# A change to a kernel

A Trainium2 kernel in Tile. Each change is traced through the code before it is run; then its result is given, and at the end why.

## The inputs

From the reference program:

~~~python
D_MODEL = 1024
BATCH = 1
SEQ = 512
DEPTH = 1
PLE_DIM = 256
POOL_WIDTH = D_MODEL // 2
POOL_GROUPS = 4
POOL_GROUP_DIM = POOL_WIDTH // POOL_GROUPS
POOL_WINDOWS = (2, 4, 8, 16)
SB_HEAD_DIM = 64
SB_HEADS = (D_MODEL // 2) // SB_HEAD_DIM
SB_WIDTH = SB_HEADS * SB_HEAD_DIM
Q_BLOCK = 128
N_BRANCHES = 2
OFF_Q = POOL_WIDTH
OFF_K = OFF_Q + SB_WIDTH
OFF_V = OFF_K + SB_WIDTH
OFF_GATE = OFF_V + SB_WIDTH
IN_WIDTH = OFF_GATE + N_BRANCHES * D_MODEL
N_GROUPS = 4
EXPERTS_PER_GROUP = 8
TOP_K_IN_GROUP = 2
D_EXPERT = D_MODEL // 2
LN_EPS = 1e-5
DEEPNORM_ALPHA = (2.0 * DEPTH) ** 0.25
DEEPNORM_BETA = (8.0 * DEPTH) ** -0.25
kernel_name = "hybrid_pool_stickbreak_hmoe_deepnorm"
_drawn_inputs = setup_inputs
def setup_inputs(seed: int = 0) -> dict:
    key = jax.random.key(seed)
    ks = jax.random.split(key, 24)
    L, D = DEPTH, D_MODEL
    def nrm(k, shape, scale):
        return jax.random.normal(k, shape, jnp.float32) * scale
    col_scale = jnp.concatenate([
        jnp.ones((POOL_WIDTH + 2 * SB_WIDTH,), jnp.float32),
        jnp.full((SB_WIDTH,), DEEPNORM_BETA, jnp.float32),
        jnp.ones((N_BRANCHES * D,), jnp.float32)])
    return {
        "x": nrm(ks[0], (BATCH, SEQ, D), 1.0),
        "p": nrm(ks[1], (DEPTH, BATCH, SEQ, PLE_DIM), 1.0),
        "w_in": nrm(ks[2], (L, D, IN_WIDTH), D ** -0.5) * col_scale,
        "w_pool": nrm(ks[3], (L, POOL_GROUPS, POOL_GROUP_DIM, POOL_GROUP_DIM), POOL_GROUP_DIM ** -0.5),
        "pool_scale": 1.0 + nrm(ks[4], (L, POOL_WIDTH), 0.1),
        "w_pu": nrm(ks[5], (L, POOL_WIDTH, D), DEEPNORM_BETA * POOL_WIDTH ** -0.5),
        "w_au": nrm(ks[6], (L, SB_WIDTH, D), DEEPNORM_BETA * SB_WIDTH ** -0.5),
        "w_o": nrm(ks[7], (L, D, D), DEEPNORM_BETA * D ** -0.5),
        "ln1_g": 1.0 + nrm(ks[8], (L, D), 0.02),
        "ln1_b": nrm(ks[9], (L, D), 0.02),
        "w_rg": nrm(ks[10], (L, D, N_GROUPS), D ** -0.5),
        "b_rg": nrm(ks[11], (L, N_GROUPS), 0.01),
        "w_re": nrm(ks[12], (L, N_GROUPS, D, EXPERTS_PER_GROUP), D ** -0.5),
        "b_re": nrm(ks[13], (L, N_GROUPS, EXPERTS_PER_GROUP), 0.01),
        "w_eg": nrm(ks[14], (L, N_GROUPS, EXPERTS_PER_GROUP, D, D_EXPERT), DEEPNORM_BETA * D ** -0.5),
        "w_eu": nrm(ks[15], (L, N_GROUPS, EXPERTS_PER_GROUP, D, D_EXPERT), DEEPNORM_BETA * D ** -0.5),
        "w_ed": nrm(ks[16], (L, N_GROUPS, EXPERTS_PER_GROUP, D_EXPERT, D), DEEPNORM_BETA * D_EXPERT ** -0.5),
        "w_pg": nrm(ks[17], (L, D, D), D ** -0.5),
        "w_pp": nrm(ks[18], (L, PLE_DIM, D), DEEPNORM_BETA * PLE_DIM ** -0.5),
        "ln2_g": 1.0 + nrm(ks[19], (L, D), 0.02),
        "ln2_b": nrm(ks[20], (L, D), 0.02),
    }
def setup_inputs(seed=0):
    import zlib
    import numpy as np
    out = dict(_drawn_inputs(seed))
    spreads = {}
    factors = {'pool_scale': 4.084,
     'ln1_g': 2.983,
     'ln1_b': 2.861,
     'b_rg': 29.469,
     'b_re': 23.484,
     'ln2_g': 8.039,
     'ln2_b': 8.368}
    for name, (base, spread) in spreads.items():
        noise = np.random.default_rng([zlib.crc32(name.encode()), seed]).standard_normal(out[name].shape)
        drawn = base * np.exp(spread * noise) if base else spread * noise
        out[name] = jnp.asarray(drawn.astype(out[name].dtype))
    for name, factor in factors.items():
        out[name] = (out[name] * factor).astype(out[name].dtype)
    return out
~~~

## The kernel

This version passes the check below. Parts that the changes do not touch are left out, as marked.

~~~python
import math
from contextlib import ExitStack
import numpy as np
import concourse.bass as bass
import concourse.tile as tile
from concourse import mybir
from concourse.bass import ds
from concourse._compat import with_exitstack
F32 = mybir.dt.float32
F32R = mybir.dt.float32r
U32 = mybir.dt.uint32
I32 = mybir.dt.int32
AF = mybir.ActivationFunctionType
OP = mybir.AluOpType
AX = mybir.AxisListType
NOSYNC = mybir.DependencyInfo(mybir.DependencyClass.NoSync, mybir.DependencyReason.DATA)
S, D = 512, 1024
NT = S // 128
KD = D // 128
HEADS, DH = 8, 64
WINDOWS = (2, 4, 8, 16)
E, FE = 32, 512
LAG = 3
FIXED, BIG, CAP = 3, 13, 64
KINDS = ("pm" "pp" "qqq" "pppp" "m")
ALPHA = 2.0 ** 0.25
EPS = 1e-5
@with_exitstack
def layer_kernel(ctx: ExitStack, tc: tile.TileContext, x, p, w_in, w_pool, pool_scale, w_pu, w_au,
# ... lines 30 to 35 left out
    def rows_bcast(ap, n):
        return bass.AP(tensor=ap.tensor, offset=ap.offset, ap=[[0, 128], [1, n]])
    cst = ctx.enter_context(tc.tile_pool(name="cst", bufs=1))
    big = ctx.enter_context(tc.tile_pool(name="big", bufs=8, side="right"))
    ps = ctx.enter_context(tc.tile_pool(name="ps", bufs=1, space=bass.MemoryType.PSUM))
    def s8(shape, dt, name):
        return big.tile(shape, dt, name=name, tag="s8")
    def mm(name="mm"):
        return ps.tile([128, 512], F32, name=name, tag="mm", bufs=4)
    def zz(name="zz"):
        return ps.tile([128, 512], F32, name=name, tag="zz", bufs=2)
    def tt(name="tt"):
        return ps.tile([128, 512], F32, name=name, tag="tt", bufs=2)
    ident = cst.tile([128, 128], F32, name="ident")
    ones = cst.tile([128, 128], F32R, name="ones")
    strict = cst.tile([128, 128], F32R, name="strict")
    onef = ones.bitcast(F32)
    nc.vector.memset(onef, 1.0)
    nc.gpsimd.affine_select(ident, onef, pattern=[[1, 128]], compare_op=OP.is_equal, fill=0.0,
                            base=0, channel_multiplier=-1)
    nc.gpsimd.affine_select(strict, onef, pattern=[[1, 128]], compare_op=OP.is_gt, fill=0.0,
                            base=0, channel_multiplier=-1)
    iota_e = cst.tile([128, E], F32, name="iota_e")
    nc.gpsimd.iota(iota_e, pattern=[[1, E]], base=0, channel_multiplier=0,
                   allow_small_or_imprecise_dtypes=True)
    iota_c = cst.tile([128, CAP], F32, name="iota_c")
    nc.gpsimd.iota(iota_c, pattern=[[1, CAP]], base=1, channel_multiplier=0,
                   allow_small_or_imprecise_dtypes=True)
    ecol = cst.tile([128, 1], F32, name="ecol")
    nc.gpsimd.iota(ecol, pattern=[[0, 1]], base=0, channel_multiplier=1, allow_small_or_imprecise_dtypes=True)
    mhalf = cst.tile([128, 1], F32, name="mhalf")
    nc.vector.memset(mhalf, -0.5)
    rcnt = cst.tile([128, 16], F32, name="rcnt")
# ... lines 69 to 71 left out
    wst_cm = tc.tile_pool(name="wst", bufs=2, side="right")
    wst = wst_cm.__enter__()
    att_cm = tc.tile_pool(name="att", bufs=1)
# ... lines 75 to 87 left out
    def wload(i):
        if i < len(wlist):
            src, a, b = wlist[i]
            wraw[i] = wst.tile([128, a, b], F32, name="wraw")
            nc.sync.dma_start(wraw[i], src)
    def wparts(i):
        if i < len(wlist):
            _, a, b = wlist[i]
            if i < len(wlist) - 1:
                hi, lo = (wst.tile([128, a, b], F32R, name=n) for n in ("whi", "wlo"))
            else:
                hi, lo = (res.tile([128, a, b], F32R, name=n, tag="x1", bufs=4) for n in ("whi", "wlo"))
# ... lines 100 to 108 left out
    def wnext():
        i = wpos[0]
        wpos[0] += 1
        wload(i + 2)
        wparts(i + 1)
        return wsplit.pop(i)
    def mm3(o, lh, ll, rh, rl, start, stop):
        nc.tensor.matmul(o, lh, rh, start=start, stop=False)
        nc.tensor.matmul(o, lh, rl, start=False, stop=False)
        nc.tensor.matmul(o, ll, rh, start=False, stop=stop)
    def warm(n):
        o = tt("warm_ps")
        for _ in range(n):
            nc.tensor.matmul(o[:, :128], ident, ident, start=True, stop=True)
    xth = [s8([128, 4, S], F32R, f"xth{i}") for i in range(2)]
    xtl = [s8([128, 4, S], F32R, f"xtl{i}") for i in range(2)]
    xrs = [att.tile([128, 2, D], F32, name="xr", tag="at", bufs=2) for _ in range(2)]
    def turn_x(tb, halves=(0, 1)):
        xr = xrs[tb // 2][:, tb % 2]
        for h in halves:
            pt = tt("xT_ps")
            for k in range(4):
                nc.tensor.transpose(pt[:, k * 128:(k + 1) * 128],
                                    xr[:, (4 * h + k) * 128:(4 * h + k + 1) * 128], ident)
            dst = xth[h][:, :, tb * 128:(tb + 1) * 128]
            src = pt.rearrange("p (k t) -> p k t", k=4)
            nc.scalar.activation(dst, src, AF.Copy)
            nc.vector.tensor_sub(xtl[h][:, :, tb * 128:(tb + 1) * 128], src, dst.bitcast(F32))
    def proj_block(o, hi, lo, c):
        for k in range(KD):
            mm3(o, hi[:, k, c * 128:(c + 1) * 128], lo[:, k, c * 128:(c + 1) * 128],
                xth[k // 4][:, k % 4, :], xtl[k // 4][:, k % 4, :], k == 0, k == KD - 1)
    LOW, HIGH = slice(0, DH), slice(DH, 128)
    qhl, khh, klo = [None] * HEADS, [None] * HEADS, [None] * 4
    def qk_tile(name, tag):
        wide = tag in ("u", "s0", "s1")
        bufs = {"qk": 10, "u": 2, "pooled": 2}.get(tag, 1)
        t = att.tile([128, 16 + S if wide else S], F32R, name=name, tag=tag, bufs=bufs)
        return t[:, :S]
    def proj_qk(half):
        hi, lo = wnext()
# ... lines 150 to 160 left out
        hi, lo = wnext()
# ... lines 162 to 174 left out
    v = att.tile([128, NT, 512], F32, name="v")
# ... lines 176 to 178 left out
    def att_front(h, tb):
# ... lines 180 to 185 left out
        l = att.tile([128, S], F32, name="l", bufs=2)
        sp = att.tile([128, S], F32, name="sp", bufs=4)
# ... lines 188 to 201 left out
    def att_back(h, tb, a):
        n = (tb + 1) * 128
        hp = h // 2
        if tb == 0:
            at_t[h] = att.tile([128, NT, S], F32, name="at", bufs=2)
        pt = tt("aT_ps")
# ... lines 208 to 219 left out
        hi = att.tile([128, S], F32R, name="aoh", tag="qk", bufs=10)
        lo = att.tile([128, S], F32R, name="aol", tag="qk", bufs=10)
# ... lines 222 to 225 left out
    def proj_gates():
        for c2 in range(8):
            hi, lo = wnext()
            if c2 % 2 == 0:
                g = s8([128, 4, S], F32, "gate")
                gates.append(g)
            for c in range(2):
                o = mm()
                proj_block(o, hi, lo, c)
                nc.scalar.activation(g[:, (c2 % 2) * 2 + c], o, AF.Copy)
                yield
    poh, pol = [None] * 4, [None] * 4
    def pool_mix():
        wp = att.tile([128, 4, 128], F32, name="wp")
        nc.sync.dma_start(wp, w_pool[0].rearrange("g c d -> c g d"))
        psc = att.tile([128, 4], F32, name="psc")
        nc.sync.dma_start(psc, pool_scale[0].rearrange("(g c) -> c g", c=128))
        pooled = {}
        def window(g, u):
            w = WINDOWS[g]
            cur, step, n = u, 1, 0
            while step < w:
                nxt = att.tile([128, 16 + S], F32, name=f"s{n % 2}", bufs=1)
# ... lines 249 to 252 left out
            m = att.tile([128, S], F32, name="pooled", bufs=2)
# ... lines 254 to 258 left out
        def mix(g):
            o = mm()
            nc.tensor.matmul(o, wp[:, g], pooled[g], start=True, stop=True)
            hi = att.tile([128, S], F32R, name="poh", bufs=4)
            lo = att.tile([128, S], F32R, name="pol", bufs=4)
            nc.scalar.activation(hi, o, AF.Copy, scale=psc[:, g:g + 1])
            nc.vector.scalar_tensor_tensor(lo, o, psc[:, g:g + 1], hi.bitcast(F32), op0=OP.mult, op1=OP.subtract)
            poh[g], pol[g] = hi, lo
        for g in range(4):
# ... lines 268 to 271 left out
            u = att.tile([128, 16 + S], F32, name="u", bufs=2)
# ... lines 273 to 282 left out
        for _ in range(4):
# ... lines 284 to 289 left out
        for _ in range(3):
# ... lines 291 to 294 left out
    ov = [mm() for _ in range(NT)]
    def proj_v(tb, kk, parts, ks=range(4)):
        ts = slice(tb * 128, (tb + 1) * 128)
        for k in ks:
            mm3(ov[tb], xth[kk][:, k, ts], xtl[kk][:, k, ts], parts[0][:, k], parts[1][:, k],
                kk == 0 and k == 0, kk == 1 and k == 3)
    with tc.manual_schedule():
        wraw[0] = wst.tile([128, 4, 512], F32, name="wraw")
        first = [wst.tile([128, 4, 512], F32R, name=n) for n in ("whi", "wlo")]
# ... lines 304 to 307 left out
        for tb in range(1, NT):
# ... lines 309 to 313 left out
        for k, eng in zip(range(4), (nc.vector, nc.gpsimd, nc.vector, nc.gpsimd)):
# ... lines 315 to 322 left out
        for tb in range(NT):
# ... lines 324 to 329 left out
        parts = wnext()
        for tb in range(NT):
            proj_v(tb, 1, parts)
            nc.scalar.activation(v[:, tb], ov[tb], AF.Copy)
    for _ in proj_qk(0):
# ... lines 335 to 346 left out
    for _ in f:
        pass
    merged = [s8([128, 2, KD, 128], F32R, "merged") for _ in range(NT)]
    for half in range(2):
        for br, (w, ah, al) in enumerate(((wpu, poh, pol), (wau, aoh, aol))):
            hi, lo = wnext()
            for c in range(4):
                g = gates[2 * br + half][:, c]
                sg = nc.scalar.activation(g, g, AF.Sigmoid)
                for le in last_exp[-8:]:
                    tc.add_manual_dep(sg.ins, le.ins.name, NOSYNC, reason="activation tables")
# ... lines 358 to 370 left out
    res = ctx.enter_context(tc.tile_pool(name="res", bufs=1))
    x1, acc = {}, {}
    def new_acc(b):
        t = res.tile([128, 2, D], F32, name="acc", bufs=2)
        for i in range(2):
            acc[b + i] = t[:, i]
    for b in (0, 2):
        new_acc(b)
    slp = ctx.enter_context(tc.tile_pool(name="slp", bufs=1))
    lnt_cm = tc.tile_pool(name="lnt", bufs=1)
    lnt = lnt_cm.__enter__()
    xtp_cm = tc.tile_pool(name="xtp", bufs=2)
    more_cm = tc.tile_pool(name="more", bufs=2, side="right")
    xtp = xtp_cm.__enter__()
    for tb in range(NT):
        nc.sync.dma_start(acc[tb], x2[tb * 128:(tb + 1) * 128])
    gb1 = s8([128, 2, D], F32, "gb1")
    gq, bq = (slp.tile([128, KD], F32, name=n) for n in ("gq", "bq"))
# ... lines 389 to 391 left out
    wrr = lnt.tile([128, KD, 36], F32, name="wrr")
# ... lines 393 to 395 left out
    rbias = lnt.tile([128, 36], F32, name="rbias")
    nc.sync.dma_start(rbias[:, :4], rows_bcast(b_rg, 4))
    nc.sync.dma_start(rbias[:, 4:], rows_bcast(b_re, E))
    gcol = lnt.tile([128, KD], F32, name="gcol")
    bcol = lnt.tile([128, KD], F32, name="bcol")
# ... lines 401 to 425 left out
    NU = len(units)
# ... lines 427 to 435 left out
    def expert(u, i):
        by_rank, r = [(g[0], g[1] + k) for g in units[u] for k in range(g[2])][i]
        if not by_rank:
            return r
        if (u, i) not in numbers:
            numbers[u, i] = nc.values_load(order[0:1, r:r + 1], engines=(mybir.EngineType.SP,), min_val=0, max_val=E - 1,
                                           skip_runtime_bounds_check_because="an expert's number")
        return numbers[u, i]
    def source(i):
        w, (u, n), ks = elist[i][:3]
        return w[ds(expert(u, n), 1)].rearrange("e p k f -> (e p) k f")[:, ks]
    FIRST = [(0, "s8"), (1, "s8"), (2, "s8"), (4, "wraw"), (5, "whi"), (6, "wlo"), (8, "wraw"), (9, "s8"), (10, "s8"),
# ... lines 448 to 451 left out
    def load_chunk(i, tag):
# ... lines 453 to 456 left out
        else:
            pool = more if tag == "more" else res if tag == "acc" else wst
            ew[i] = pool.tile([128, a, b], F32, name="ew", tag=tag, bufs=2)
# ... lines 460 to 465 left out
    def eload_first(n):
        while len(ew) < n:
            load_chunk(*FIRST[len(ew)])
    free, done, kept, keep = [], [0], [0], [0]
    def eload_past(n):
        while done[0] < n:
            tag = room_of[done[0]]
            done[0] += 1
            if tag == "s8" and kept[0] < keep[0]:
                kept[0] += 1
            elif tag != "acc":
                free.append(tag)
        while free and len(ew) < len(elist):
            load_chunk(sequence[len(ew)], free.pop(0))
    def give_back():
        free.extend(["s8"] * kept[0])
        kept[0] = keep[0] = 0
        eload_past(done[0])
    def norm_scale(pool, st):
        mv = pool.tile([128, 2], F32, name="mv", bufs=2)
        rs = pool.tile([128, 2], F32, name="rs", bufs=2)
        nc.vector.bn_aggr(mv, st)
        nc.vector.tensor_scalar(rs[:, :1], mv[:, 1:2], EPS, None, op0=OP.add)
        nc.gpsimd.tensor_tensor(rs[:, :1], rs[:, :1], mhalf, op=OP.pow)
        return rs, mv
    posm = cst.tile([128, NT, E], F32, name="posm")
    comb = cst.tile([128, NT, E], F32, name="comb")
    msk = cst.tile([128, NT, E], F32R, name="msk")
    ranked = {}
    order = cst.tile([128, E], I32, name="order")
    room = cst.tile([128, E], F32, name="room")
    x1T, lts = {}, {}
    def split_transpose(dst, src, between=None):
        for h in range(2):
            pt = tt("x1T_ps")
            for k in range(4):
                nc.tensor.transpose(pt[:, k * 128:(k + 1) * 128],
                                    src[:, (4 * h + k) * 128:(4 * h + k + 1) * 128], ident)
            pt = pt.rearrange("p (k t) -> p k t", k=4)
            nc.scalar.activation(dst[:, 0, 4 * h:4 * h + 4], pt, AF.Copy)
            nc.vector.tensor_sub(dst[:, 1, 4 * h:4 * h + 4], pt, dst[:, 0, 4 * h:4 * h + 4].bitcast(F32))
            if between and not h:
                between()
    def turn(tb, between=None):
        x1T[tb] = xtp.tile([128, 2, KD, 128], F32R, name="x1T")
        split_transpose(x1T[tb], acc[tb], between)
    def route(tb):
        lp = zz("lg_ps")
        for k in range(KD):
            if k == KD - 1:
                for kl in range(KD):
                    nc.tensor.matmul(lp[:36, :128], wr2[:, kl, :36], x1T[tb][:, 1, kl], start=False, stop=False)
            nc.tensor.matmul(lp[:72, :128], wr2[:, k], x1T[tb][:, 0, k], start=k == 0, stop=k == KD - 1)
        lt = (cst, lnt)[tb % 2].tile([72, 128], F32, name="lt")
        nc.scalar.activation(lt, lp[:72, :128], AF.Copy)
        lts[tb] = lt
    def fold_logits(o, tb):
        nc.tensor.matmul(o[:, tb % 2 * 40:tb % 2 * 40 + 40], lts[tb], fold[:72], start=True, stop=True)
    def t4(n, name, dt=F32):
        return lnt.tile([128, NT, n], dt, name=name)
    def bc(ap, shape):
        return ap.to_broadcast(shape)
    lg, gm, m8 = t4(40, "lg"), t4(8, "gm"), t4(8, "m8")
    sel = lnt.tile([128, NT, E], F32, name="sel", tag="wrr")
    oh = lnt.tile([128, 2, NT, E], F32, name="oh")
    oh1, oh2 = oh[:, 0], oh[:, 1]
    gi, i8, gif, e12, pen = t4(8, "gi", U32), t4(8, "i8", U32), t4(1, "gif"), t4(2, "e12"), t4(4, "pen")
    def choose(lp, b):
        n = slice(b, b + 2)
        nc.vector.tensor_add(lg[:, n], lp[:, :80].rearrange("p (b c) -> p b c", b=2), bc(lbias[:, None], [128, 2, 40]))
        for tb in range(b, b + 2):
            nc.vector.max(gm[:, tb], lg[:, tb, :8])
        for tb in range(b, b + 2):
            nc.vector.max_index(gi[:, tb], gm[:, tb], lg[:, tb, :8])
        nc.vector.tensor_copy(gif[:, n], gi[:, n, :1])
        nc.vector.tensor_tensor(pen[:, n], bc(iota_e[:, None, :4], [128, 2, 4]), bc(gif[:, n], [128, 2, 4]),
                                op=OP.not_equal)
        nc.vector.scalar_tensor_tensor(sel[:, n].rearrange("p b (g e) -> p b g e", g=4),
                                       bc(pen[:, n, :, None], [128, 2, 4, 8]), -1.0e30,
                                       lg[:, n, 8:].rearrange("p b (g e) -> p b g e", g=4), op0=OP.mult, op1=OP.add)
        for tb in range(b, b + 2):
            nc.vector.max(m8[:, tb], sel[:, tb])
        for tb in range(b, b + 2):
            nc.vector.max_index(i8[:, tb], m8[:, tb], sel[:, tb])
        nc.vector.tensor_copy(e12[:, n], i8[:, n, :2])
        io = bc(iota_e[:, None, :], [128, 2, E])
        nc.vector.tensor_tensor(oh1[:, n], io, bc(e12[:, n, :1], [128, 2, E]), op=OP.is_equal)
        nc.vector.tensor_tensor(oh2[:, n], io, bc(e12[:, n, 1:], [128, 2, E]), op=OP.is_equal)
        nc.vector.tensor_add(msk[:, n], oh1[:, n], oh2[:, n])
    def place(b):
        pp = zz("pos_ps")
        n = slice(b, b + 2)
        nc.tensor.matmul(pp[:, :2 * E], strict, msk[:, n].rearrange("p b e -> p (b e)"), start=True, stop=False)
        for tb in range(b):
            nc.tensor.matmul(pp[:, :2 * E], ones, bc(msk[:, tb:tb + 1], [128, 2, E]), start=False, stop=False)
        nc.tensor.matmul(pp[:, E:2 * E], ones, msk[:, b], start=False, stop=True)
        nc.vector.scalar_tensor_tensor(posm[:, n].rearrange("p b e -> p (b e)"), pp[:, :2 * E], 1.0,
                                       msk[:, n].rearrange("p b e -> p (b e)").bitcast(F32), op0=OP.add, op1=OP.mult)
    def count_tokens():
        ct = zz("ct_ps")
        for tb in range(NT):
            nc.tensor.matmul(ct[:, :E], ones, msk[:, tb], start=tb == 0, stop=tb == NT - 1)
        key, own = (lnt.tile([128, E], F32, name=n, tag=t) for n, t in (("key", "rbias"), ("own", "lbias")))
        kcol, rcol = (lnt.tile([128, 1], F32, name=n, tag=t) for n, t in (("kcol", "pen"), ("rcol", "e12")))
        nc.vector.scalar_tensor_tensor(key, ct[:, :E], float(E), iota_e, op0=OP.mult, op1=OP.subtract)
        nc.vector.tensor_scalar(key[:, :FIXED], key[:, :FIXED], -1.0e5, None, op0=OP.add)
        nc.vector.tensor_mul(own[:E], key[:E], ident[:E, :E])
        nc.vector.tensor_reduce(kcol[:E], own[:E], axis=AX.X, op=OP.add)
        nc.vector.tensor_scalar(own[:E], key[:E], kcol[:E], None, op0=OP.is_gt)
        nc.vector.tensor_reduce(rcol[:E], own[:E], axis=AX.X, op=OP.add)
        nc.vector.tensor_scalar(key[:E], iota_e[:E], rcol[:E], None, op0=OP.is_equal)
        return ct, key, rcol
    def rank(ct, at, rcol):
        o = zz("rk_ps")
        nc.tensor.matmul(o[:, :E], ecol[:E].to_broadcast([E, 128]), at[:E], start=True, stop=True)
        nc.tensor.matmul(o[:, E:2 * E], rcol[:E].to_broadcast([E, 128]), ident[:E, :E], start=True, stop=True)
        nc.vector.tensor_copy(order, o[:, :E])
        rk, over = (lnt.tile([128, E], F32, name=n, tag=t) for n, t in (("rk", "fold"), ("over", "i8")))
        nc.vector.tensor_copy(rk, o[:, E:2 * E])
        nc.vector.tensor_scalar(room, rk, BIG - 0.5, float(CAP // 2), op0=OP.is_lt, op1=OP.mult)
        nc.vector.tensor_scalar(over, rk, E - FIXED - 0.5, float(CAP // 2), op0=OP.is_gt, op1=OP.mult)
        nc.vector.scalar_tensor_tensor(room, room, float(CAP // 2), over, op0=OP.add, op1=OP.add)
        nc.vector.tensor_sub(over, ct[:, :E], room)
        countf = lnt.tile([128, 1], F32, name="countf")
        nc.vector.tensor_reduce(countf, over, axis=AX.X, op=OP.max)
        nc.vector.tensor_scalar(countf, countf, 0.0, None, op0=OP.max)
        nc.vector.tensor_copy(count, countf)
        return rk
    def weigh():
        dd, sp = (lnt.tile([128, NT, 5], F32, name=n, tag=t) for n, t in (("dd", "gi"), ("sgp", "stats")))
        sm, rc, gp = t4(5, "sgm"), t4(4, "rc"), t4(1, "gp")
        nc.vector.tensor_sub(dd[:, :, :4], lg[:, :, :4], bc(gm[:, :, :1], [128, NT, 4]))
        nc.vector.tensor_sub(dd[:, :, 4:], m8[:, :, 0:1], m8[:, :, 1:2])
        nc.scalar.activation(sp, dd, AF.Sigmoid)
        nc.scalar.activation(sm, dd, AF.Sigmoid, scale=-1.0)
        nc.vector.reciprocal(rc, sm[:, :, :4])
        nc.vector.tensor_mul(rc, sp[:, :, :4], rc)
        nc.vector.tensor_reduce(gp.rearrange("p b o -> p (b o)"), rc, axis=AX.X, op=OP.add)
        nc.vector.reciprocal(gp, gp)
        w2 = lnt.tile([128, 2, NT, 1], F32, name="w2")
        nc.vector.tensor_mul(w2[:, 0], sp[:, :, 4:], gp)
        nc.vector.tensor_mul(w2[:, 1], sm[:, :, 4:], gp)
        full = [128, 2, NT, E]
        t = lnt.tile(full, F32, name="by_two", tag="G")
        nc.vector.tensor_mul(t, oh, bc(w2, full))
        nc.vector.tensor_add(comb, t[:, 0], t[:, 1])
        return w2
    def relabel(rk, w2):
        full = [128, 2, NT, E]
        t, u = (lnt.tile(full, F32, name=n) for n in ("by_rank", "by_slot"))
        r2, s2 = (lnt.tile([128, 2, NT, 1], F32, name=n) for n in ("r2", "s2"))
        nc.vector.tensor_mul(t, oh, bc(rk[:, None, None, :], full))
        nc.vector.tensor_reduce(r2.rearrange("p i b o -> p (i b o)"), t.rearrange("p i b e -> p (i b) e"), axis=AX.X,
                                op=OP.add)
        nc.vector.tensor_mul(u, oh, bc(posm[:, None], full))
        nc.vector.tensor_reduce(s2.rearrange("p i b o -> p (i b o)"), u.rearrange("p i b e -> p (i b) e"), axis=AX.X,
                                op=OP.add)
        nc.vector.tensor_tensor(t, bc(iota_e[:, None, None, :], full), bc(r2, full), op=OP.is_equal)
        for x in (s2, w2):
            v = cst.tile([128, NT, E], F32, name="ranked", tag="lt" if x is w2 else "msk")
            nc.vector.tensor_mul(u, t, bc(x, full))
            nc.vector.tensor_add(v, u[:, 0], u[:, 1])
            ranked[x is w2] = v
    count = cst.tile([128, 1], I32, name="count")
    stats = lnt.tile([128, NT, 2, 6], F32, name="stats")
    def out_proj(tb, half, o, parts, ks=range(KD)):
        for k in ks:
            hi, lo = parts[k // 4]
            mm3(o[tb], merged[tb][:, 0, k], merged[tb][:, 1, k], hi[:, k % 4], lo[:, k % 4], k == 0, k == KD - 1)
    def residual(tb, half, o):
        cs = slice(half * 512, (half + 1) * 512)
        nc.vector.scalar_tensor_tensor(acc[tb][:, cs], acc[tb][:, cs], ALPHA, o[tb], op0=OP.mult, op1=OP.add)
        nc.vector.bn_stats(stats[:, tb, half], acc[tb][:, cs])
    scales = {}
    halves = (slice(0, 512), slice(512, 1024))
    def moments(tb):
        scales[tb] = norm_scale(lnt, stats[:, tb])
    def shift(tb):
        rs, mv = scales[tb]
        nc.vector.tensor_scalar(rs[:, 1:], mv[:, :1], rs[:, :1], -1.0, op0=OP.mult, op1=OP.mult)
    def normalise(tb):
        rs, _ = scales[tb]
        for cs in halves:
            nc.scalar.activation(acc[tb][:, cs], acc[tb][:, cs], AF.Identity, scale=rs[:, :1], bias=rs[:, 1:])
    def turned(t, h):
        return t.rearrange("p (k m) -> p m k", k=KD)[:, 64 * h:64 * h + 64]
    def keep_high(tb, hs=(0, 1)):
        if 0 in hs:
            x1[tb] = res.tile([128, 2, D], F32R, name="x1", bufs=4)
        for h in hs:
            nc.scalar.activation(turned(x1[tb][:, 0], h), acc[tb][:, halves[h]].rearrange("p (m k) -> p m k", k=KD), AF.Copy)
    def keep_low(tb, h, eng):
        eng.tensor_sub(turned(x1[tb][:, 1], h), acc[tb][:, halves[h]].rearrange("p (m k) -> p m k", k=KD),
                       turned(x1[tb][:, 0], h).bitcast(F32))
    o = [mm() for _ in range(NT)]
    parts = [wnext() for _ in range(2)]
    eload_first(3)
    for kk in range(2):
        for tb in range(NT):
            out_proj(tb, 0, o, parts, range(4 * kk, 4 * kk + 4))
    for tb in range(NT):
        residual(tb, 0, o)
    ob = tt("rb_ps")
    for k in range(KD):
        nc.tensor.matmul(ob[:, :36], bcol[:, k:k + 1].to_broadcast([128, 128]), wrr[:, k], start=k == 0,
                         stop=k == KD - 1)
    lbias = lnt.tile([128, 40], F32, name="lbias")
    nc.vector.memset(lbias, -3.0e38)
    nc.vector.tensor_add(lbias[:, :4], rbias[:, :4], ob[:, :4])
    nc.vector.tensor_add(lbias[:, 8:], rbias[:, 4:], ob[:, 4:36])
    nc.vector.tensor_mul(wrr, wrr, gcol[:, :, None].to_broadcast([128, KD, 36]))
    wr2 = lnt.tile([128, KD, 72], F32R, name="wr2")
    nc.scalar.activation(wr2[:, :, :36], wrr, AF.Copy)
    nc.vector.tensor_sub(wr2[:, :, 36:], wrr, wr2[:, :, :36].bitcast(F32))
    fold = lnt.tile([128, 40], F32, name="fold")
    nc.vector.memset(fold, 0.0)
    nc.vector.tensor_add(fold[:, :4], ident[:, :4], ident[:, 36:40])
    nc.vector.tensor_add(fold[:, 8:], ident[:, 4:36], ident[:, 40:72])
    o = [mm() for _ in range(NT)]
    parts = [wnext() for _ in range(2)]
    eload_first(7)
    xgs = {}
    def slots_and_weights(u):
        c = 0
        for by_rank, first, n, cap in units[u]:
            yield [t[:, :, first:first + n] for t in ((ranked[False], ranked[True]) if by_rank else (posm, comb))] + [
                n, cap, slice(c, c + n * cap)]
            c += n * cap
    def one_hots(G, us, b):
        for i, u in enumerate(us):
            for pos, _, n, cap, cs in slots_and_weights(u):
                shape = [128, 2, n, cap]
                nc.vector.tensor_tensor(G[:, :, i, cs].rearrange("p b (e c) -> p b e c", e=n),
                                        iota_c[:, None, None, :cap].to_broadcast(shape),
                                        pos[:, b:b + 2, :, None].to_broadcast(shape), op=OP.is_equal)
    def gather(G, o, kb, tbs):
        whole = len(tbs) == NT
        n = G[0].shape[2] * 128
        for kx in range(2):
            cs = slice((2 * kb + kx) * 128, (2 * kb + kx + 1) * 128)
            for tb in tbs:
                for i in range(2):
                    nc.tensor.matmul(o[:, kx * 256:kx * 256 + n], x1[tb][:, i, cs],
                                     G[tb // 2][:, tb % 2].rearrange("p u s -> p (u s)"),
                                     start=whole and tb == i == 0,
                                     stop=tb == NT - 1 and i == 1 and (whole or kx == 1))
    def open_bank(o):
        nc.tensor.matmul(o, strict[:, :1].to_broadcast([128, 128]), strict[:, None].to_broadcast([128, 4, 128]),
                         start=True, stop=False)
    def slots_of(us):
        for j in us:
            xgs[j] = slp.tile([128, KD, 128], F32, name="xg", bufs=2)
    def keep_slots(us, o, kb):
        o = o.rearrange("p (k e s) -> p k e s", k=2, e=2)
        for i in range(2):
            k = 2 * kb + i
            nc.scalar.activation(xgs[us[0]][:, k], o[:, i, 0], AF.Identity, scale=gq[:, k:k + 1], bias=bq[:, k:k + 1])
            if len(us) > 1:
                nc.vector.tensor_scalar(xgs[us[1]][:, k], o[:, i, 1], gq[:, k:k + 1], bq[:, k:k + 1], op0=OP.mult,
                                        op1=OP.add)
    def weights_of(j):
        if j < NU - 1:
            Gw = ex.tile([128, NT, 128], F32, name="Gw", tag="yh", bufs=2)
        else:
            Gw = outs[1][:, 0, :512].rearrange("p (b s) -> p b s", b=NT)
        for pos, com, n, cap, cs in slots_and_weights(j):
            shape = [128, NT, n, cap]
            G4 = Gw[:, :, cs].rearrange("p b (e c) -> p b e c", e=n)
            nc.vector.tensor_tensor(G4, iota_c[:, None, None, :cap].to_broadcast(shape),
                                    pos[:, :, :, None].to_broadcast(shape), op=OP.is_equal)
            nc.vector.tensor_mul(G4, G4, com[:, :, :, None].to_broadcast(shape))
        return Gw
    def turn_one_hots(Gw):
        o = tt("gt_ps")
        for tb in range(NT):
            nc.tensor.transpose(o[:, tb * 128:(tb + 1) * 128], Gw[:, tb], ident)
        Gt = slp.tile([128, S], F32R, name="Gt", bufs=1)
        ws = slp.tile([128, 1], F32, name="ws", bufs=1)
        nc.vector.tensor_scalar(Gt, o, 0.0, None, op0=OP.is_gt)
        nc.vector.tensor_reduce(ws, o, axis=AX.X, op=OP.add)
        return Gt, ws
    def renew(tb):
        if tb % 2 == 0:
            new_acc(tb)
        hi, lo = (x1[tb][:, i].rearrange("p (k m) -> p m k", k=KD).bitcast(F32) for i in range(2))
        nc.vector.tensor_add(acc[tb].rearrange("p (m k) -> p m k", k=KD), hi, lo)
        nc.vector.tensor_mul(acc[tb], acc[tb], gb1[:, 0])
        nc.vector.tensor_add(acc[tb], acc[tb], gb1[:, 1])
        nc.scalar.activation(acc[tb], acc[tb], AF.Copy, scale=ALPHA)
    def inner(j, n, o, ks):
        ne = n_experts[j]
        for k in ks:
            for i, cs in columns[j]:
                nc.tensor.matmul(o[cs], xgs[j][:, k, cs],
                                 ew[chunk0[j] + ne * (2 * n + k // 4) + i][:, k % 4], start=k == 0, stop=k == KD - 1)
            if k % 4 == 3:
                eload_past(chunk0[j] + ne * (2 * n + k // 4 + 1))
    with tc.manual_schedule():
        G = [lnt.tile([128, 2, 1, 128], F32R, name="G")]
# ... lines 765 to 777 left out
        shift(1)
        out_proj(2, 1, o, parts, range(0, 2))
        route(0)
        normalise(1)
        out_proj(2, 1, o, parts, range(2, 6))
        turn(1)
        keep_high(0)
        lg2 = zz("lg2_ps")
        fold_logits(lg2, 0)
        out_proj(2, 1, o, parts, range(6, 8))
        eload_first(10)
        residual(2, 1, o)
        moments(2)
        keep_low(0, 0, pool)
        keep_low(0, 1, dve)
        shift(2)
        out_proj(3, 1, o, parts, range(0, 2))
        route(1)
        normalise(2)
        out_proj(3, 1, o, parts, range(2, 3))
        fold_logits(lg2, 1)
        choose(lg2, 0)
        out_proj(3, 1, o, parts, range(3, 8))
        eload_first(13)
        residual(3, 1, o)
# ... lines 803 to 805 left out
        keep_high(1, (0,))
        shift(3)
        normalise(3)
        xs = [mm("xg_ps") for _ in range(4)]
        for o in xs:
            open_bank(o)
        route(2)
        keep_high(1, (1,))
        keep_low(1, 0, pool)
        keep_low(1, 1, dve)
        one_hots(G[0], (0,), 0)
        turn(3)
        keep_high(2)
        keep_low(2, 0, pool)
        route(3)
        xtp_cm.__exit__(None, None, None)
        more = more_cm.__enter__()
        eload_first(16)
        lg2 = zz("lg2_ps")
        fold_logits(lg2, 2)
        fold_logits(lg2, 3)
        for kb in range(2):
            gather(G, xs[kb], kb, (0, 1))
        keep_high(3)
        keep_low(2, 1, dve)
        choose(lg2, 2)
        keep_low(3, 0, pool)
        place(2)
        keep_low(3, 1, dve)
        eload_first(17)
        for kb in range(2, 4):
            gather(G, xs[kb], kb, (0, 1))
        G.append(lnt.tile([128, 2, 1, 128], F32R, name="G", tag="wr2"))
        one_hots(G[1], (0,), 2)
        counted = count_tokens()
        slots_of((0,))
        for kb in range(4):
            gather(G, xs[kb], kb, (2, 3))
            keep_slots((0,), xs[kb], kb)
            if kb == 1:
                first = mm()
                rk = rank(*counted)
            if kb:
                inner(0, 0, first, range(2 * kb - 2, 2 * kb))
        inner(0, 0, first, range(6, 8))
        relabel(rk, weigh())
    lnt_cm.__exit__(None, None, None)
    ex_cm = tc.tile_pool(name="ex", bufs=1)
    ex = ex_cm.__enter__()
    def pair(j, other, extra):
        last = j == NU - 1
        m = range(j + 1, min(j + 3, NU)) if j % 2 == 0 else None
        def embed(i):
            for _ in range(extra[i]):
                next(emb)
            keep[0] = KEEP.get((j, i), keep[0])
        h = ex.tile([128, FE], F32, name="h", bufs=1)
        four = n_experts[j] == 4
        def scatter():
            if other:
                next(other)
                next(other)
        for n in range(2):
            if j or n:
                o = mm()
                inner(j, n, o, range(KD // 2))
                embed(2 * n)
                if four:
                    scatter()
                inner(j, n, o, range(KD // 2, KD))
            else:
                o = first
            o, ht = o.rearrange("p (m f) -> p f m", f=4), h.rearrange("p (f m) -> p f m", f=4)
            if n == 0:
# ... lines 880 to 896 left out
        hT = ex.tile([128, 4, 128], F32, name="hT", tag="h", bufs=1)
# ... lines 898 to 903 left out
        if m:
            G = [ex.tile([128, 2, len(m), 128], F32R, name="G", tag="yl", bufs=2) for _ in range(2)]
# ... lines 906 to 913 left out
        embed(3)
        o = [mm(), mm()]
        if last:
            Gt, ws = turn_one_hots(Gw)
# ... lines 918 to 923 left out
        for f in range(4):
            for c in range(2):
                outer(j, hT, f, c, o[c])
            if f % 2:
                eload_past(chunk0[j] + n_experts[j] * (4 + (f + 1) // 2))
            if m and f % 2:
                og = [zz("xg_ps") for _ in range(2)]
                for i in range(2):
                    gather(G, og[i], f - 1 + i, range(NT))
                    keep_slots(m, og[i], f - 1 + i)
            if f == 1:
                embed(4)
                Gt, ws = turn_one_hots(Gw)
        embed(5)
        y = [weighted(o[c], ws) for c in range(2)]
        if j == 0:
            renew(2)
# ... lines 941 to 944 left out
    def outer(j, hT, f, c, o):
        ne = n_experts[j]
        for i, cs in columns[j]:
            nc.tensor.matmul(o[cs], hT[:, f, cs],
                             ew[chunk0[j] + ne * (4 + f // 2) + i][:, f % 2, halves[c]], start=f == 0, stop=f == 3)
    def weighted(o, ws):
        yh = ex.tile([128, 512], F32R, name="yh", bufs=2)
        yl = ex.tile([128, 512], F32R, name="yl", bufs=2)
        nc.scalar.activation(yh, o, AF.Copy, scale=ws)
        nc.vector.scalar_tensor_tensor(yl, o, ws, yh.bitcast(F32), op0=OP.mult, op1=OP.subtract)
        return yh, yl
    def split_acc(c):
        if c == 0:
            assert kept[0] >= 7
            outs.extend(s8([128, 2, D], F32, "outs") for _ in range(2))
            acc2["one"] = s8([128, 128], F32R, "one")
            nc.scalar.activation(acc2["one"], ident, AF.Copy)
            for n in ("acch", "accl"):
                acc2[n] = [s8([128, 2, D], F32R, n) for _ in range(2)]
        for tb in range(NT):
            h, l = (acc2[n][tb // 2][:, tb % 2, halves[c]] for n in ("acch", "accl"))
            nc.scalar.activation(h, acc[tb][:, halves[c]], AF.Copy)
            nc.gpsimd.tensor_sub(l, acc[tb][:, halves[c]], h.bitcast(F32))
            acc2[tb, c] = h, l
    acc2, outs = {}, []
    def scatter_steps(Gt, y):
        for c in range(2):
            cs = slice(c * 512, (c + 1) * 512)
            for tb in range(NT):
                o = (zz, mm)[tb > 1]("sc_ps")
                for i in range(2):
                    nc.tensor.matmul(o, Gt[:, tb * 128:(tb + 1) * 128], y[c][i], start=i == 0, stop=i == 1)
                nc.vector.tensor_add(acc[tb][:, cs], acc[tb][:, cs], o)
                yield
    def embedding():
        def load(q):
            cs = slice(q * 256, (q + 1) * 256)
            raw = s8([128, KD, 256], F32, "pgr"), ex.tile([128, 2, 256], F32, name="ppr", bufs=1)
            for r, w in zip(raw, (wpg, wpp)):
                nc.sync.dma_start(r, w[:, :, cs])
            return raw
        def rows(b):
            xf = s8([128, 2, D], F32, "xf")
            for i in range(2):
                nc.gpsimd.tensor_add(xf[:, i], x1[b + i][:, 0].bitcast(F32), x1[b + i][:, 1].bitcast(F32))
            return [xf[:, i] for i in range(2)]
        def turn_x1(xt, src):
            for h in range(2):
                pt = tt("x1T_ps")
                t = ex.tile([128, 4, 128], F32, name="x1t", tag="pph", bufs=1)
# ... lines 995 to 1006 left out
        nc.sync.dma_start(pr, p[0, 0].rearrange("(b t) c -> t b c", t=128))
        xf = rows(0)
        yield
        assert kept[0] >= 4
        pT = s8([128, 2, 2, S], F32R, "pT")
        for c in range(2):
            pt = tt("pT_ps")
            for tb in range(NT):
                nc.tensor.transpose(pt[:, tb * 128:(tb + 1) * 128], pr[:, tb, c * 128:(c + 1) * 128], ident)
            nc.scalar.activation(pT[:, 0, c], pt, AF.Copy)
            nc.vector.tensor_sub(pT[:, 1, c], pt, pT[:, 0, c].bitcast(F32))
        raw = load(0)
        yield
        xT = []
        for tb in range(NT):
            assert kept[0] >= (5, 6, 6, 7)[tb]
            if tb == 0:
                xf += rows(2)
            xt = s8([128, 2, KD, 128], F32R, "xT")
            xT.append(xt)
# ... lines 1027 to 1031 left out
        def split(raw):
            hi = s8([128, KD, 256], F32R, "pgh"), ex.tile([128, 2, 256], F32R, name="pph", bufs=1)
            lo = s8([128, KD, 256], F32R, "pgl"), ex.tile([128, 2, 256], F32R, name="ppl", bufs=1)
            for r, h, l in zip(raw, hi, lo):
                nc.scalar.activation(h, r, AF.Copy)
                nc.gpsimd.tensor_sub(l, r, h.bitcast(F32))
            return hi, lo
        yield
        assert kept[0] == 8
        for q in range(4):
            cs = slice(q * 256, (q + 1) * 256)
            (gh, ph), (gl, pl) = split(raw)
            if q < 3:
                raw = load(q + 1)
            yield
            for tb in range(NT):
                ts = slice(tb * 128, (tb + 1) * 128)
                o = zz("pg_ps")
                for k in range(KD):
                    mm3(o[:, :256], xT[tb][:, 0, k], xT[tb][:, 1, k], gh[:, k], gl[:, k], k == 0, k == KD - 1)
                for k in range(2):
                    mm3(o[:, 256:], pT[:, 0, k, ts], pT[:, 1, k, ts], ph[:, k], pl[:, k], k == 0, k == 1)
                sg = ex.tile([128, 256], F32, name="sg", bufs=1)
                nc.scalar.activation(sg, o[:, :256], AF.Sigmoid)
                nc.vector.tensor_mul(sg, o[:, 256:], sg)
                nc.gpsimd.tensor_add(acc[tb][:, cs], acc[tb][:, cs], sg)
                yield
    OWN = (512, 512, 640, 832)
    moments2 = {}
    def spread(tb, src):
        st = moments2[tb] = slp.tile([128, 2, 6], F32, name="st", bufs=2)
        for h in range(2):
            nc.vector.bn_stats(st[:, h], src[h])
    def scale_of(tb):
        moments2[tb] = norm_scale(slp, moments2[tb])
    def second_norm(tb, src, between=None):
        rs, mv = moments2[tb]
        o = outs[tb // 2][:, tb % 2]
        n = OWN[tb]
        lo, mid, hi = slice(0, 512), slice(512, n), slice(n, D)
        nc.vector.scalar_tensor_tensor(o[:, lo], src[0], mv[:, :1], gb[:, 0, lo], op0=OP.subtract, op1=OP.mult)
        if between:
            between()
        nc.scalar.activation(rs[:, 1:], rs[:, :1], AF.Copy, scale=-1.0)
        nc.scalar.activation(rs[:, 1:], mv[:, :1], AF.Copy, scale=rs[:, 1:])
        nc.scalar.activation(o[:, 512:], src[1], AF.Identity, scale=rs[:, :1], bias=rs[:, 1:])
        nc.gpsimd.tensor_mul(o[:, hi], o[:, hi], gb[:, 0, hi])
        nc.vector.scalar_tensor_tensor(o[:, lo], o[:, lo], rs[:, :1], gb[:, 1, lo], op0=OP.mult, op1=OP.add)
        nc.sync.dma_start(out2[tb * 128:(tb + 1) * 128, lo], o[:, lo])
        nc.gpsimd.tensor_add(o[:, hi], o[:, hi], gb[:, 1, hi])
        if n > 512:
            nc.vector.tensor_mul(o[:, mid], o[:, mid], gb[:, 0, mid])
            nc.vector.tensor_add(o[:, mid], o[:, mid], gb[:, 1, mid])
        nc.sync.dma_start(out2[tb * 128:(tb + 1) * 128, 512:], o[:, 512:])
    EMB = {3: (0, 0, 0, 1, 0, 0), 4: (1, 1, 1, 1, 1, 1), 5: (2, 2, 1, 2, 2, 1), 6: (2, 2, 1, 2, 1, 1)}
    KEEP = {(2, 5): 2, (3, 1): 4, (3, 5): 5, (4, 0): 6, (4, 1): 7, (4, 2): 8}
    with tc.manual_schedule():
        emb = embedding()
        other = None
        for j in range(NU):
            if j == NU - 2:
                keep[0] = 8
            elif j == max(EMB) + 1:
                for _ in emb:
                    assert False
                give_back()
            y = pair(j, other, EMB.get(j, (0,) * 6))
            other = scatter_steps(*y)
        gb = s8([128, 2, D], F32, "gb")
# ... lines 1101 to 1104 left out
        def keep_sum(tb):
            for c in (1, 0):
                nc.scalar.activation(acc[tb][:, halves[c]], total[tb][c], AF.Copy)
        for tb in range(NT):
            total.append([bank("sum_ps") for bank in ((zz, zz), (tt, tt), (mm, mm), (mm, mm))[tb]])
            for c in range(2):
                for i in range(2):
                    nc.tensor.matmul(total[tb][c], acc2["one"], acc2[tb, c][i], start=i == 0, stop=False)
            for c in range(2):
                for i in range(2):
                    nc.tensor.matmul(total[tb][c], Gt[:, tb * 128:(tb + 1) * 128], y[c][i], start=False, stop=i == 1)
            spread(tb, total[tb])
            if tb:
# ... lines 1118 to 1127 left out
    with tc.If(most > 0):
        with tc.tile_pool(name="ovf", bufs=1) as ov:
            x1T2 = ov.tile([128, KD, S], F32, name="x1T2")
            for tb in range(NT):
                t = ov.tile([128, D], F32, name="x1f")
# ... lines 1133 to 1141 left out
            wov = ov.tile([128, NT, E], F32, name="wov")
            nc.vector.tensor_tensor(wov, posm, room[:, None].to_broadcast([128, NT, E]), op=OP.is_gt)
            nc.vector.tensor_mul(wov, wov, comb)
            with tc.For_i(0, E, 1) as e:
                wc = ov.tile([128, NT], F32, name="wc")
                nc.vector.tensor_copy(wc, wov[:, :, ds(e, 1)].rearrange("p b e -> p (b e)"))
                wge = ov.tile([128, KD, FE], F32, name="wge")
                wue = ov.tile([128, KD, FE], F32, name="wue")
                wde = ov.tile([128, 4, D], F32, name="wde")
                for t, w in ((wge, weg), (wue, weu), (wde, wed)):
                    nc.sync.dma_start(t, w[ds(e, 1)].rearrange("e p k f -> (e p) k f"))
                for tb in range(NT):
# ... lines 1154 to 1160 left out
                    hh = ov.tile([128, FE], F32, name="hh")
# ... lines 1162 to 1167 left out
                    hT = ov.tile([128, 4, 128], F32, name="ohT")
# ... lines 1169 to 1181 left out
_INS = ['x', 'p', 'w_in', 'w_pool', 'pool_scale', 'w_pu', 'w_au', 'w_o', 'ln1_g', 'ln1_b', 'w_rg', 'b_rg',
        'w_re', 'b_re', 'w_eg', 'w_eu', 'w_ed', 'w_pg', 'w_pp', 'ln2_g', 'ln2_b']
_OUTS = [((1, S, D), 'float32')]
def kernel(**inputs):
# ... lines 1186 to 1189 left out
    for name in _INS:
        a = np.ascontiguousarray(inputs[name])
        arrays[f"in_{name}_dram"] = a
        args.append(nc.dram_tensor(f"in_{name}_dram", a.shape, mybir.dt.from_np(a.dtype), kind="ExternalInput").ap())
    for i, (shape, dtype) in enumerate(_OUTS):
        dt = mybir.dt.from_np(np.dtype(dtype))
        args.append(nc.dram_tensor(f"out_{i}_dram", shape, dt, kind="ExternalOutput").ap())
# ... lines 1197 to 1201 left out
~~~

## The check

Each version is built for the chip and then run in the instruction-level simulator with its race detector on. The run must end, and the outputs must be finite and agree with the reference within bounds. A version can fail by a data race, a semaphore race, a deadlock, NaN or inf, wrong values, a read of memory that it has not written, or a refusal by the build. The simulator fills memory that was never written with NaN and refuses most reads of bytes that still belong to an earlier tile. Tile gives a tile its slot at its first write; tiles of one tag take their slots in the order in which the code first writes them, while other ready work may be reordered; a deadlock over slots is found when the kernel is built. The race detector takes semaphore waits and drains, with what follows from them, as order. Queue order serves between TensorE's matmuls and transposes, except in the row-tile case below; on another engine it does not order a compute instruction's write after an earlier compute instruction's read, whatever the distance. It also counts as data races, when nothing orders them, two engines on one PSUM bank and 32-partition quadrant, reads included; two matmuls from different row tiles of one tiling mode into one bank and quadrant; and two Pool instructions in which different Q7 cores both read or both write the same 16 partitions, the cores being counted from each operand's start partition. A wait on an engine's compute instruction covers its earlier compute instructions. Most reads of SBUF or PSUM bytes last written under another tensor's name are refused, padding included.

## Change 1, to the kernel above

~~~diff
--- before.py
+++ after.py
@@ -698,20 +698,34 @@
                 nc.vector.tensor_tensor(G[:, :, i, cs].rearrange("p b (e c) -> p b e c", e=n),
                                         iota_c[:, None, None, :cap].to_broadcast(shape),
                                         pos[:, b:b + 2, :, None].to_broadcast(shape), op=OP.is_equal)
-    def gather(G, o, kb, tbs):
-        whole = len(tbs) == NT
+    def gather(G, o, kb):
         n = G[0].shape[2] * 128
         for kx in range(2):
             cs = slice((2 * kb + kx) * 128, (2 * kb + kx + 1) * 128)
-            for tb in tbs:
+            for tb in range(NT):
                 for i in range(2):
                     nc.tensor.matmul(o[:, kx * 256:kx * 256 + n], x1[tb][:, i, cs],
                                      G[tb // 2][:, tb % 2].rearrange("p u s -> p (u s)"),
-                                     start=whole and tb == i == 0,
-                                     stop=tb == NT - 1 and i == 1 and (whole or kx == 1))
-    def open_bank(o):
-        nc.tensor.matmul(o, strict[:, :1].to_broadcast([128, 128]), strict[:, None].to_broadcast([128, 4, 128]),
-                         start=True, stop=False)
+                                     start=tb == i == 0, stop=tb == NT - 1 and i == 1)
+    def gather_rows(G, o, c, tbs):
+        for tb in tbs:
+            for i in range(2):
+                nc.tensor.matmul(o[c], G[tb // 2][:, tb % 2, 0], x1[tb][:, i, halves[c]], start=tb == i == 0,
+                                 stop=tb == NT - 1 and i == 1)
+    def turn_rows(rows, h):
+        pt = tt("xgT_ps")
+        for k in range(4):
+            nc.tensor.transpose(pt[:, k * 128:(k + 1) * 128], rows[:, (4 * h + k) * 128:(4 * h + k + 1) * 128], ident)
+        for i in range(4):
+            k = 4 * h + i
+            src, g, b = pt[:, i * 128:(i + 1) * 128], gq[:, k:k + 1], bq[:, k:k + 1]
+            if i % 2:
+                nc.vector.tensor_scalar(xgs[0][:, k], src, g, b, op0=OP.mult, op1=OP.add)
+            else:
+                nc.scalar.activation(xgs[0][:, k], src, AF.Identity, scale=g, bias=b)
+    def busy(n):
+        for _ in range(n):
+            nc.tensor.matmul(spare, strict, strict[:, None].to_broadcast([128, 4, 128]), start=True, stop=True)
     def slots_of(us):
         for j in us:
             xgs[j] = slp.tile([128, KD, 128], F32, name="xg", bufs=2)
@@ -806,17 +820,19 @@
         keep_high(1, (0,))
         shift(3)
         normalise(3)
-        xs = [mm("xg_ps") for _ in range(4)]
-        for o in xs:
-            open_bank(o)
+        spare = mm("spare_ps")
+        xs = [mm("xg_ps") for _ in range(2)]
+        busy(4)
         route(2)
         keep_high(1, (1,))
         keep_low(1, 0, pool)
         keep_low(1, 1, dve)
         one_hots(G[0], (0,), 0)
+        busy(4)
         turn(3)
         keep_high(2)
         keep_low(2, 0, pool)
+        busy(5)
         route(3)
         xtp_cm.__exit__(None, None, None)
         more = more_cm.__enter__()
@@ -824,30 +840,34 @@
         lg2 = zz("lg2_ps")
         fold_logits(lg2, 2)
         fold_logits(lg2, 3)
-        for kb in range(2):
-            gather(G, xs[kb], kb, (0, 1))
         keep_high(3)
-        keep_low(2, 1, dve)
+        keep_low(2, 1, pool)
+        for c in range(2):
+            gather_rows(G, xs, c, (0, 1))
         choose(lg2, 2)
         keep_low(3, 0, pool)
+        keep_low(3, 1, pool)
+        busy(10)
         place(2)
-        keep_low(3, 1, dve)
         eload_first(17)
-        for kb in range(2, 4):
-            gather(G, xs[kb], kb, (0, 1))
         G.append(lnt.tile([128, 2, 1, 128], F32R, name="G", tag="wr2"))
         one_hots(G[1], (0,), 2)
         counted = count_tokens()
         slots_of((0,))
-        for kb in range(4):
-            gather(G, xs[kb], kb, (2, 3))
-            keep_slots((0,), xs[kb], kb)
-            if kb == 1:
-                first = mm()
-                rk = rank(*counted)
-            if kb:
-                inner(0, 0, first, range(2 * kb - 2, 2 * kb))
-        inner(0, 0, first, range(6, 8))
+        rows = lnt.tile([128, D], F32, name="rows")
+        busy(3)
+        for c in range(2):
+            gather_rows(G, xs, c, (2, 3))
+            if c:
+                nc.vector.tensor_copy(rows[:, halves[c]], xs[c])
+            else:
+                nc.scalar.activation(rows[:, halves[c]], xs[c], AF.Copy)
+        turn_rows(rows, 0)
+        turn_rows(rows, 1)
+        first = mm()
+        inner(0, 0, first, range(0, 4))
+        rk = rank(*counted)
+        inner(0, 0, first, range(4, 8))
         relabel(rk, weigh())
     lnt_cm.__exit__(None, None, None)
     ex_cm = tc.tile_pool(name="ex", bufs=1)
@@ -926,14 +946,19 @@
                 outer(j, hT, f, c, o[c])
             if f % 2:
                 eload_past(chunk0[j] + n_experts[j] * (4 + (f + 1) // 2))
-            if m and f % 2:
+            if m and j and f % 2:
                 og = [zz("xg_ps") for _ in range(2)]
                 for i in range(2):
-                    gather(G, og[i], f - 1 + i, range(NT))
+                    gather(G, og[i], f - 1 + i)
                     keep_slots(m, og[i], f - 1 + i)
             if f == 1:
                 embed(4)
                 Gt, ws = turn_one_hots(Gw)
+        if j == 0:
+            for kb in range(4):
+                og = zz("xg_ps")
+                gather(G, og, kb)
+                keep_slots(m, og, kb)
         embed(5)
         y = [weighted(o[c], ws) for c in range(2)]
         if j == 0:
@@ -1032,9 +1057,10 @@
         def split(raw):
             hi = s8([128, KD, 256], F32R, "pgh"), ex.tile([128, 2, 256], F32R, name="pph", bufs=1)
             lo = s8([128, KD, 256], F32R, "pgl"), ex.tile([128, 2, 256], F32R, name="ppl", bufs=1)
-            for r, h, l in zip(raw, hi, lo):
+            parts = [(t[0][:, :4], t[0][:, 4:], t[1]) for t in (raw, hi, lo)]
+            for r, h, l, eng in zip(*parts, (nc.gpsimd, nc.vector, nc.gpsimd)):
                 nc.scalar.activation(h, r, AF.Copy)
-                nc.gpsimd.tensor_sub(l, r, h.bitcast(F32))
+                eng.tensor_sub(l, r, h.bitcast(F32))
             return hi, lo
         yield
         assert kept[0] == 8
@@ -1083,8 +1109,8 @@
             nc.vector.tensor_mul(o[:, mid], o[:, mid], gb[:, 0, mid])
             nc.vector.tensor_add(o[:, mid], o[:, mid], gb[:, 1, mid])
         nc.sync.dma_start(out2[tb * 128:(tb + 1) * 128, 512:], o[:, 512:])
-    EMB = {3: (0, 0, 0, 1, 0, 0), 4: (1, 1, 1, 1, 1, 1), 5: (2, 2, 1, 2, 2, 1), 6: (2, 2, 1, 2, 1, 1)}
-    KEEP = {(2, 5): 2, (3, 1): 4, (3, 5): 5, (4, 0): 6, (4, 1): 7, (4, 2): 8}
+    EMB = {3: (1, 0, 0, 0, 0, 0), 4: (1, 1, 1, 1, 2, 0), 5: (2, 2, 1, 2, 2, 1), 6: (2, 2, 1, 2, 1, 1)}
+    KEEP = {(2, 2): 2, (3, 1): 4, (3, 3): 5, (3, 5): 6, (4, 0): 7, (4, 1): 8}
     with tc.manual_schedule():
         emb = embedding()
         other = None
~~~

### Trace

1. The hunks, in order.
   - `gather` loses `tbs`, its start flag becomes `tb == i == 0`, and `open_bank` goes. `gather_rows`, `turn_rows` and `busy` are new; they touch `xs`, tag `tt`, `xgs[0]` and `spare`.
   - The second manual-schedule part takes `spare` plus two `xs` from tag `mm` instead of four `xs`, and adds `busy` calls.
   - `keep_low(2, 1)` and `keep_low(3, 1)` move to `pool`. New tile `rows`, [128, 1024] F32 in `lnt`. The four-trip `kb` loop becomes two gathers, two turns, `inner` over 0..3, `rank`, then `inner` over 4..7.
   - In `pair`, gathers for j == 0 move behind the f loop, with one `zz` bank at a time.
   - `split` divides the first weight into two halves, with subtractions on Pool and Vector. `EMB` and `KEEP` get new numbers.

2. Layout of `gather_rows`. Stationary `G[tb // 2][:, tb % 2, 0]` is tokens by 128 slots; moving `x1[tb][:, i, halves[c]]` is tokens by 512. The output is slots by 512 columns, one full bank. Column k*128+m of `x1` holds feature m*8+k, by `turned`. Does transposing column block k give what `gather` gave? Yes: partition m, free axis slot, for block k, and `gq[:, k:k + 1]`, `bq[:, k:k + 1]` match. For h=0, i=0..3 gives k=0..3; for h=1, k=4..7. All eight are written.

3. Accumulation. For c=0, `start` is true only at tb=0, i=0; the (2,3) call continues with start false and stops at tb=3, i=1. Each `xs[c]` owns its bank, so no other `first_mm` clears its bits; the Trainium skill's PSUM page confines the clear to the bank and quadrants written. In the shortened `gather`, the kx=1 start comes after the kx=0 group has finished, so the cleared bits cost nothing.

4. Slots of tag `mm`. First writes run `spare` (in `busy(4)`), `xs[0]`, `xs[1]`, `first`, then the `mm()` of pair 0 at n=1. The first four replace `o[0]`..`o[3]` of the output projection, all read by `residual(…, 1, o)` earlier. The fifth takes `spare`'s slot, whose last write is `busy(3)`, earlier in PE order. Nothing later in the code is needed to free any of them.
   Tag `zz` runs `route(2)`, `route(3)`, `lg2`, `pos_ps`, `ct_ps`, `rk_ps`; `rk_ps` takes the slot of `pos_ps`, already read by `place(2)`. `ct` keeps its own slot. No cycle appears.

5. Space for `rows`, 4096 bytes. Near the `more` period: big 65536, wst 49152, more 16384, res 49152, about 4384 for cst, about 10592 for slp, and lnt about 10528+4096=14624. That makes 209824 against about 208 KiB. `xtp` is also 16384, so its period weighs the same. The visible tiles leave about 3 KiB; the lines left out could add to this.

6. Operands. `busy` multiplies F32R `strict` by a broadcast of itself, 512 columns into one bank. `spare` is never read and is finite. `rows` is F32, turned against F32 `ident`. The half 0 write is on ScalarE, half 1 on VectorE, each from its own PSUM bank. In `turn_rows`, both engines read one `tt` bank alternately; Tile serializes two engines within a tensor's bank. The Pool subtractions touch SBUF only, from partition 0, so core k meets its own partitions each time.

7. What did the old loop order besides data? Its lines were `if kb == 1: first = mm(); rk = rank(*counted)` and then `inner(0, 0, first, range(2 * kb - 2, 2 * kb))`. By hand: kb=1 runs `rank` then k=0,1; kb=2 runs k=2,3; kb=3 runs k=4,5. `inner` holds `if k % 4 == 3: eload_past(...)`, so the first `eload_past` fell at k=3, after `rank`.
   The new order is `inner(0, 0, first, range(0, 4))`, then `rk = rank(*counted)`. The call at k=3 now comes first.

8. What does that call do? Unit 0 has kind "p". The 16 experts with 64 places (13 big, 3 fixed) and 16 with 32 fit 7 "p", 3 "q" and 2 "m" units, so "p" is two experts and "m" is three. With `ne = 2`, `chunk0[0] = 0`, n=0 and k=3, the call is `eload_past(2)`.
   `done` goes 0 to 2, taking `room_of[0]` and `room_of[1]`, which `FIRST` gives as `(0, "s8"), (1, "s8")`. `keep[0]` is 0, so both go to `free`. Then `while free and len(ew) < len(elist)` loads two chunks at once: with 17 present from `eload_first(17)`, these are `sequence[17]` and `sequence[18]`, the 18th and 19th chunks.

9. Can both belong to experts whose number needs no rank? Each expert has six chunks: `inner` uses offsets 0..3 and `outer` 4..5. `key[:, :FIXED]` is pushed down by 1e5, so FIXED=3 experts sit outside the ranked ones, giving 18 chunks. At least one of the first 19 must belong to a ranked expert, whatever order `sequence` has.
   For such a chunk, `source` calls `expert`, which calls `nc.values_load(order[0:1, r:r + 1], engines=(mybir.EngineType.SP,), ...)`. The printed writer of `order` is `nc.vector.tensor_copy(order, o[:, :E])` in `rank`, which has not been issued. `numbers` cannot hold the value from earlier, since any earlier load would itself precede the write.
   Part of `load_chunk`, the tail of `FIRST` and the units list are left out; the count above rests on the constants and the printed indexing.

10. Does scheduling save this? The code is under `tc.manual_schedule()`, and dependencies are recorded from instructions already traced. A read traced before any write has no writer to wait for; the later `tensor_copy` would only wait behind the read. So SP reads `order` with nothing written in it, and the expert index derives from that.

11. Remaining places. In pair 0, `G` sits in tag `yl` and its gathers come before `weighted` writes `yl`, so the slots are free. `xgs[2]` needs the slot of `xgs[0]`, whose last `inner` is earlier. `by_two` in tag `G` follows the last use of `G[0]`. The `split` pieces cover 0..3, 4..7 and the second weight.
   For `EMB`, units 3 and 4 still total 7 steps against 1+6=7 before. The asserts against the new `KEEP` depend partly on left-out lines of `pair`.

12. Forecast. The gather rewrite, banks and slots hold on the printed lines. The first fault is the load of a ranked expert's number from `order` before `rank` writes it, and it is certain on every schedule once the 19th chunk is requested. It should show as a read of memory never written, ahead of any wrong weights. A refusal by the builder at that same read is the less likely form.

Verdict before the run: it reads memory that it has not written, or goes out of bounds (chance of passing: 7 in 100).

### Result

The version read memory that it had not written, or went out of bounds.

~~~text
RuntimeError: Attempt to read data for sbuf tensor order_2362 (id: 233) accessed memory that's uninitialized
~~~

## Trying a fix

Steps 7 to 10 found this fault: `order_2362` is the tile `order`, and id 233 is that tensor's id. `inner(0, 0, first, range(0, 4))` issues `eload_past` at k=3, ahead of its only printed writer, `rank`. That call has to follow `rank`; k=0 to 2 may stay ahead.

~~~diff
--- before.py
+++ after.py
@@ -866,7 +866,7 @@
         turn_rows(rows, 1)
         first = mm()
-        inner(0, 0, first, range(0, 4))
+        inner(0, 0, first, range(0, 3))
         rk = rank(*counted)
-        inner(0, 0, first, range(4, 8))
+        inner(0, 0, first, range(3, 8))
         relabel(rk, weigh())
     lnt_cm.__exit__(None, None, None)
~~~

The first `eload_past` now comes after the write of `order`, so the number load has a writer to wait for. All eight k still run once, with start at k=0 and stop at k=7, and `rank` uses another PSUM tile. No tile or byte is added. The build got past its asserts and space checks; what remains is a race or wrong values in the rearranged gathers that the early stop hid. Chance of passing: 88 in 100.

The patched version passed the check.

The pass confirms that calling `rank` before the k=3 trip closes the fault (the patched version was not run on a chip). It cures: the load of a number from `order` now has an earlier writer to wait for. Given up is one trip, k=3, ahead of `rank`; k=0 to 2 stay ahead. Calling `rank` directly before one undivided `inner` would be another place. The change's other hunks were not tested one by one.

## Why change 1 failed

The rule, from the code and the message: in straight code Tile by itself makes a read wait for a writer only if that writer is traced before it, so `nc.values_load` on `order` has to be traced after `rank`. Before the change the loop protected these lines, calling `rank` at kb == 1, ahead of the first k = 3.

A chip would be harmed too: SP would take stale bytes as an expert's number, with the runtime bounds check skipped, and could fetch wrong weights or from a wrong address (not run).

The trace in hindsight. The forecast was right. Steps 7 to 10 decided it. Steps 8 and 9 rested partly on left-out lines (`units`, the tail of `FIRST`, `load_chunk`, `sequence`); the message bears out their conclusion, though it does not say which chunk asked first. The space doubt of step 5 is settled, since this version built and reached the simulator with `rows` in place. The `EMB` and `KEEP` doubt of step 11 is settled as well: those asserts run while the kernel is built, and the patched version, which passed, keeps the same tables.

To carry over. When a change moves a compute call that also triggers prefetches, count the loads it requests and check that the writer of every index they read is traced before the load that reads it.
